# A change to a kernel

A Trainium2 kernel in raw Bass. Each change is traced through the code before it is run; then its result is given, and at the end why.

## The inputs

From the reference program:

~~~python
D_MODEL = 1024
BATCH = 1
SEQ = 1024
DEPTH = 1
HEAD_DIM = 64
N_Q_HEADS = D_MODEL // HEAD_DIM
N_KV_HEADS = 2
GQA_GROUP = N_Q_HEADS // N_KV_HEADS
WINDOW = 128
ATTN_WIDTH = N_Q_HEADS * HEAD_DIM
KV_WIDTH = N_KV_HEADS * HEAD_DIM
N_BUCKETS = 32
MAX_DISTANCE = 128
SGU_WIDTH = D_MODEL
SGU_GROUPS = 8
SGU_GROUP_DIM = SGU_WIDTH // SGU_GROUPS
CHUNK = 128
N_BRANCHES = 2
EPS = 1e-6
NEG_INF = -1e30
SPLITS = (ATTN_WIDTH, KV_WIDTH, KV_WIDTH, ATTN_WIDTH, SGU_WIDTH, SGU_WIDTH, SGU_WIDTH, D_MODEL, D_MODEL)
IN_COLS = 2 * ATTN_WIDTH + 2 * KV_WIDTH + 3 * SGU_WIDTH + N_BRANCHES * D_MODEL
kernel_name = "hybrid_swa_sink_gmlp_gated_block"
_drawn_inputs = setup_inputs
def setup_inputs(seed: int = 0) -> dict:
    key = jax.random.key(seed)
    ks = jax.random.split(key, 16)
    f32 = jnp.float32
    nrm = lambda k, shape, s: jax.random.normal(k, shape, f32) * s
    return {
        "x": nrm(ks[0], (BATCH, SEQ, D_MODEL), 1.0),
        "rel_bias": nrm(ks[1], (N_BUCKETS, N_Q_HEADS), 0.5),
        "pre_norm": 1.0 + nrm(ks[2], (DEPTH, D_MODEL), 0.05),
        "post_norm": 1.0 + nrm(ks[3], (DEPTH, D_MODEL), 0.05),
        "w_in": nrm(ks[4], (DEPTH, D_MODEL, IN_COLS), D_MODEL ** -0.5),
        "sinks": nrm(ks[5], (DEPTH, N_Q_HEADS), 0.5),
        "sgu_ln_g": 1.0 + nrm(ks[6], (DEPTH, SGU_WIDTH), 0.05),
        "sgu_ln_b": nrm(ks[7], (DEPTH, SGU_WIDTH), 0.02),
        "w_spatial": nrm(ks[8], (DEPTH, SGU_GROUPS, CHUNK, CHUNK), CHUNK ** -0.5),
        "b_spatial": 1.0 + nrm(ks[9], (DEPTH, SGU_GROUPS, CHUNK), 0.1),
        "w_branch_a": nrm(ks[10], (DEPTH, ATTN_WIDTH, D_MODEL), ATTN_WIDTH ** -0.5),
        "w_branch_b": nrm(ks[11], (DEPTH, SGU_WIDTH, D_MODEL), SGU_WIDTH ** -0.5),
        "w_out": nrm(ks[12], (DEPTH, D_MODEL, D_MODEL), D_MODEL ** -0.5),
    }
def setup_inputs(seed=0):
    import zlib
    import numpy as np
    out = dict(_drawn_inputs(seed))
    spreads = {}
    factors = {'sinks': 8.0, 'sgu_ln_g': 2.929, 'sgu_ln_b': 7.314}
    for name, (base, spread) in spreads.items():
        noise = np.random.default_rng([zlib.crc32(name.encode()), seed]).standard_normal(out[name].shape)
        drawn = base * np.exp(spread * noise) if base else spread * noise
        out[name] = __import__('jax').numpy.asarray(drawn.astype(out[name].dtype))
    for name, factor in factors.items():
        out[name] = (out[name] * factor).astype(out[name].dtype)
    return out
~~~

## The kernel

This version passes the check below. Parts that the changes do not touch are left out, as marked.

~~~python
import numpy as np
import concourse.bass as bass
from concourse import mybir
from contextlib import ExitStack
P = 128
D_MODEL = 1024
SEQ = 1024
HEAD_DIM = 64
N_HEADS = D_MODEL // HEAD_DIM
N_KV = 2
KT = D_MODEL // P
NT = SEQ // P
HALF = 512
N_BUCKETS = 32
MAX_DISTANCE = 128
WINDOW = 128
EPS = 1e-6
NEG_INF = -1e30
HEAD_PAIRS = N_HEADS // 2
BIAS_ROW = 3 * P
SINK_W = P + 1
WARM_UP = 24
# ... lines 23 to 30 stand in the diff
GA_COL = V_COL + N_KV * HEAD_DIM
U_COL = GA_COL + D_MODEL
VB_COL = U_COL + D_MODEL
GB_COL = VB_COL + D_MODEL
MGA_COL = GB_COL + D_MODEL
MGB_COL = MGA_COL + D_MODEL
FIRST_U, PAIRS = 16, 24
U_ORDER = (0, 4, 1, 5, 2, 6, 3, 7)
LEFT = {1: 0, 2: 1, 6: 2, 7: 3, 5: 4, 3: 5, 4: 6}
RIGHT = {1: 0, 2: 1, 6: 2, 7: 3, 5: 4, 4: 5, 3: 6}
STEPS = (2, 6, 7, 5, 1, 3, 4)
ORDER = (1, 2, 7, 4, 6, 5, 3)
BRANCH_A, BRANCH_B, OUTPUT = 0, 1, 2
OUT_ROWS = (4, 5, 6, 7, 0, 1, 2, 3)
def phase(st, x):
    return 7 * st + ORDER.index(x)
def unit(st, x, i):
    return 4 * phase(st, x) + i + 1
def kind(n):
# ... lines 50 to 85 left out
def build(nc, x, rel_bias, pre_norm, post_norm, w_in, sinks, sgu_ln_g, sgu_ln_b,
# ... lines 87 to 97 left out
    mix_d = nc.dram_tensor("mix_d", [KT, P, SEQ], f32)
    bmat_d = nc.dram_tensor("bmat_d", [P, KT * P], f32)
    ht_d = nc.dram_tensor("ht_d", [KT, P, SEQ], f32)
    k_d = nc.dram_tensor("k_d", [2, P, SEQ], i32)
    ta_d = nc.dram_tensor("ta_d", [KT, P, SEQ], f32)
    tb_d = nc.dram_tensor("tb_d", [KT, P, SEQ], f32)
    ga_d = nc.dram_tensor("ga_d", [KT, P, SEQ], f32)
    gb_d = nc.dram_tensor("gb_d", [KT, P, SEQ], f32)
# ... lines 106 to 108 left out
    with ExitStack() as ctx:
        def sb(name, shape, dt=f32, scope=ctx):
            return scope.enter_context(nc.sbuf_tensor(name, shape, dt))
        def sem(name):
            return ctx.enter_context(nc.semaphore(name))
        ident = sb("ident", [P, P])
        before = sb("before", [P, P])
        neg_half = sb("neg_half", [P, 1])
        ssq = sb("ssq", [P, 2])
        msq = sb("msq", [P, 2])
# ... lines 119 to 124 left out
        pre_col = sb("pre_col", [P, KT])
# ... lines 126 to 128 left out
        g_col = sb("g_col", [P, KT])
        b_col = sb("b_col", [P, KT])
# ... lines 131 to 134 left out
        with ExitStack() as s_pairs:
# ... lines 136 to 143 left out
            with ExitStack() as s0:
                b12 = sb("b12", [P, 2 * OPW], f32r, s0)
                ws_st = sb("ws_st", [P, KT * 2 * P], f32r, s0)
                x_both = sb("x_both", [P, 2 * D_MODEL], f32, s0)
                mix_b = [sb(f"mix_b{b}", [P, KT * P], f32, s0) for b in range(2)]
                pre_b = sb("pre_b", [P, D_MODEL], f32, s0)
                wsp = sb("wsp", [P, KT * P], f32, s0)
# ... lines 151 to 185 left out
        ps_t = ctx.enter_context(nc.psum_tensor("ps_t", [P, 1024], f32))
        ps_m = ctx.enter_context(nc.psum_tensor("ps_m", [P, 1024], f32))
        ps_s, ps_p = ps_t[:, 0:512], ps_t[:, 512:768]
        ps_a = (acc[0][:, 0:HALF], acc[0][:, HALF:1024])
        ps_b, ps_c = acc[1][:, 0:HALF], acc[1][:, HALF:1024]
        bank_a = (ps_t[:, 0:HALF], ps_t[:, HALF:1024], ps_m[:, 0:HALF], ps_m[:, HALF:1024])
# ... lines 192 to 194 left out
        pre_in, x0_bs_in, wsp_in = sem("pre_in"), sem("x0_bs_in"), sem("wsp_in")
        small_in, bias_out, skew_out = sem("small_in"), sem("bias_out"), sem("skew_out")
        made = sem("made")
        ssq_ok, msq_ok, rstd_ok, h_ok, tr_done = sem("ssq_ok"), sem("msq_ok"), sem("rstd_ok"), sem("h_ok"), sem("tr_done")
        hs_hi, hs_lo, hc_ok = sem("hs_hi"), sem("hs_lo"), sem("hc_ok")
        x0_tr = sem("x0_tr")
# ... lines 201 to 203 left out
        unit_done = sem("unit_done")
        gelu_ok = [sem(f"gelu_ok{b}") for b in range(2)]
        act_made, dve_made, rw_done, bmat_ok, bmat_out = (
            sem("act_made"), sem("dve_made"), sem("rw_done"), sem("bmat_ok"), sem("bmat_out"))
# ... lines 208 to 255 left out
            return mv[:, bass.ds(2 * 2 * OPW + k * 1024, 1024)]
        def vb_lo_tile(k):
            return mv[:, bass.ds(2 * 2 * OPW + 8192 + k * 1024, 1024)]
        e1 = (ev[:, 0:HALF], ev[:, HALF:2 * HALF])
        e2 = (ev[:, 2 * HALF:3 * HALF], ev[:, 3 * HALF:4 * HALF])
        v_buf = (ev[:, 0:1024], ev[:, 1024:2048])
        junk, junk_0 = c12[:, :].bitcast(bf16), c22[:, :].bitcast(bf16)
        hc = (sums[:, 0:1024], sums[:, 1024:2048])
        land = (raw[0][:, :], raw[1][:, :], raw[2][:, :], ev[:, 1024:2048])
        VN = 5 * HALF
        vn_hi, vn_lo = w_hi[:, VN:VN + 1024], w_lo[:, VN:VN + 1024]
        k_w, v_w = slice(0, 1024), slice(1024, 2048)
        ws4 = ws_st[:, :].rearrange("p (g x t) -> p g x t", g=KT, x=2)
        x_b = (x_both[:, 0:D_MODEL], x_both[:, D_MODEL:2 * D_MODEL])
        h_buf = (pre_b[:, :], wsp[:, :], raw[2][:, :], raw[0][:, :], raw[1][:, :], pre_b[:, :], wsp[:, :], raw[0][:, :])
        t_tmp = (sums[:, :], x_both[:, :])
        k_tmp = (q_st[0], q_st[1])
        bias_row, rel_t = c22[0:N_HEADS, 0:BIAS_ROW], c22[0:N_HEADS, BIAS_ROW:BIAS_ROW + N_BUCKETS]
# ... lines 274 to 280 stand in the diff
            return slice(blk % 4 * 2 + h, blk % 4 * 2 + h + 1)
        def neg_w(blk, h):
            c = (blk % 2 * 2 + h) * SINK_W
            return neg_s[:, c:c + SINK_W]
        bmat = ub[:, 3072:4096]
        m_buf = [ub[:, i % 2 * 1024:(i % 2 + 1) * 1024] for i in range(KT - 1)] + [sums[:, 0:1024]]
        tt_buf = [ub[:, 2048:3072]] * (KT - 1) + [sums[:, 1024:2048]]
        acc_q = {11: acc_a[:, 0:OPW], 22: acc_a[:, OPW:2 * OPW], 12: acc_b[:, 0:OPW], 21: acc_b[:, OPW:2 * OPW]}
        w_q = {11: w_a[:, 0:OPW], 12: w_a[:, OPW:2 * OPW], 21: w_b[:, 0:OPW], 22: w_b[:, OPW:2 * OPW]}
        g_q = {11: g_a[:, 0:OPW], 21: g_a[:, OPW:2 * OPW], 22: g_b[:, 0:OPW], 12: g_b[:, OPW:2 * OPW]}
        tb_q = {11: tb[0][:, :], 21: tb[1][:, :], 22: tb[0][:, :], 12: tb[1][:, :]}
        out_junk = [tb[1][:, b * HALF:(b + 1) * HALF] for b in range(4)]
        x_r = [(w_a, w_b)[r // 4][:, (r % 4) * 1024:(r % 4 + 1) * 1024] for r in range(NT)]
        def left_q(st):
            if st == BRANCH_B:
                return {11: w_q[22], 21: w_q[11], 12: w_q[21], 22: w_q[12]}
            return w_q if st == BRANCH_A else {11: acc_q[11], 12: acc_q[21], 21: acc_q[12], 22: acc_q[22]}
        def right_q(st):
# ... lines 299 to 318 left out
        def k3(buf):
            return buf.rearrange("p (k s) -> p k s", k=KT)
        def h_dst(x, half, t):
            base = h_part(4 * half, t)[:, bass.ds(x * OPW, OPW)]
            return base.rearrange("p (k s) -> p k s", k=4)[:, :, bass.ds((t % 4) * P, P)]
        def first_raw(n):
            return raw[(L_PAIR + 2 * n) % 3]
        def second_raw(n):
            return raw[(L_PAIR + 2 * n + 1) % 3]
        def wait_raw(eng, load):
            eng.wait_ge(raw_in[load % 3], raw_count(load))
        def attention_at(n, s):
            if not 1 <= n <= FIRST_U:
                return None
            return (n - 1) // 2, s + (0 if n % 2 else 7)
        @block.sync
        def _(sp):
            def load_x(t):
                sp.dma_start(x_b[t % 2], x[0, bass.ds(t * P, P), :]).then_inc(x_in[t % 2], 16)
            def load_vb(k):
                if k >= 4:
# ... lines 340 to 346 stand in the diff
                sp.dma_start(mix_d[:, :, bass.ds(t * P, P)].rearrange("g p s -> p g s"),
                             k3(mix_b[t % 2][:, :])).then_inc(mix_out[t % 2], 16)
            def load_cols(load, src, col):
                sp.dma_start(raw[load % 3][:, :].rearrange("p (k c) -> p k c", c=P),
                             src[:, :, bass.ds(col, P)]).then_inc(raw_in[load % 3], 16)
            sp.dma_start(x_b[0][:, 0:HALF], x[0, 0:P, 0:HALF]).then_inc(x0_bs_in, 16)
            sp.dma_start(pre8, pre_norm[0].rearrange("(k p) -> k p", p=P)).then_inc(small_in, 16)
            sp.dma_start(x_b[0][:, HALF:], x[0, 0:P, HALF:]).then_inc(x_in[0], 16)
            load_vb(0)
            load_x(1)
# ... lines 357 to 374 stand in the diff
            wait_vb_lo(sp, 4)
            load_cols(L_K, w_in_t, K_COL)
            wait_vb_lo(sp, 5)
            load_cols(L_V, w_in_t, V_COL)
            sp.wait_ge(bmat_ok, 1)
            sp.dma_start(bmat_d[:, :], wsp[:, :]).then_inc(bmat_out, 16)
            for t in range(4, NT):
                sp.wait_ge(tr_done, t)
                load_x(t)
                spill_h(t - 2)
                spill_mix(t - 4)
                if t == 6:
                    sp.wait_ge(made, MADE_BIAS)
                    sp.dma_start(bias_d[:, :], bias_row).then_inc(bias_out, 16)
                if t == 7:
                    sp.wait_ge(bias_out, 16)
                    sp.dma_start(skew_d[:, :, :], bass.AP(bias_d, 0, [[BIAS_ROW, N_HEADS], [0, P], [1, BIAS_ROW]])).then_inc(skew_out, 16)
            spill_h(NT - 2)
            spill_mix(NT - 4)
# ... lines 394 to 400 stand in the diff
                    sp.wait_ge(kvl_ok, i - 2)
                if i in (5, 6):
                    sp.wait_ge(t_ok, 4)
                if i == 7:
                    sp.wait_ge(t_ok, 8)
                sp.dma_start(h_buf[i], ht_d[bass.ds(i // 2 + 4 * (i % 2), 1), :, :].rearrange("a p s -> p (a s)")
                             ).then_inc(raw_in[L_H[i] % 3] if i in L_H else h_in[i % 5], 16)
            wait_vb_lo(sp, 6)
            for b in range(2):
                sp.wait_ge(hc_out[b], 16 * NT // 2)
            for i in range(5):
                load_h(i)
            spill_mix(NT - 3)
            for i in range(5, NT):
                load_h(i)
            def pair_source(n):
                if n < FIRST_U:
                    i = n // 2
# ... lines 419 to 476 left out
            def load_mix(i):
                if i >= KT:
                    return
                g = U_ORDER[i]
                if i == KT - 1:
# ... lines 482 to 536 left out
            for n in range(PAIRS):
                for s in range(7):
# ... lines 539 to 565 left out
                    if n == PAIRS - 1 and s == 0:
                        load_mix(KT - 1)
# ... lines 568 to 617 left out
                    sp.wait_ge(op_ok, j + 1)
                else:
                    sp.wait_ge(oy_ok, j + 2)
                y_store(OUT_ROWS[j], 0)
            sp.wait_ge(y_out, 16 * 2 * NT)
        @block.tensor
        def _(pe):
            def vb_mms(t, first, last):
                b = t % 2
                for m in range(first, last):
                    k, x, hf = m // 6, (0, 2, 1)[m % 6 // 2], m % 2
                    left = h_part(k, t)[:, bass.ds((OPW if x == 2 else 0) + (k % 4) * HALF + (t % 4) * P, P)]
                    right = (vb_lo_tile if x == 1 else vb_hi_tile)(k)[:, hf * HALF:(hf + 1) * HALF]
                    ins = nc.tensor.matmul(acc[b][:, hf * HALF:(hf + 1) * HALF], left, right, start=(m < 2), stop=(m >= 46),
                                           skip_group_check=True)
                return ins
            def transpose_x(t, half):
                pe.wait_ge(x0_bs_in if not t and not half else x_in[t], 16)
                for k in range(4 * half, 4 * half + 4):
# ... lines 637 to 643 stand in the diff
            def mix(t):
                pe.wait_ge(vnl_ok, t + 1)
                if t:
                    pe.wait_ge(mix_ok, t)
                else:
                    pe.wait_ge(bmat_ok, 1)
                pe.wait_ge(hc_ok, min(t + 3, NT) if t else 4)
                pe.wait_ge(hs_lo, (min(t + 3, NT) if t else 4) + 2)
                for g in range(KT):
                    c = slice(g * P, (g + 1) * P)
                    o = (ps_m, ps_t)[g // 4][:, g % 4 * 2 * P:(g % 4 + 1) * 2 * P]
                    nc.tensor.matmul(o, vn_hi[:, c], ws_st[:, g * 2 * P:(g + 1) * 2 * P], start=True, stop=False,
                                     skip_group_check=True)
# ... lines 657 to 668 stand in the diff
                    vb_mms(t, 8, 30)
                    mix(0)
                    vb_mms(t, 30, 48).then_inc(unit_done, 1)
                    return
                vb_mms(t, 0, 12)
                mix(t - 2)
                vb_mms(t, 12, 26)
                if t < NT - 1:
                    pe.wait_ge(mix_ok, t - 1)
                    pe.wait_ge(hc_ok, t + 1)
                    transpose_h(t + 1)
                vb_mms(t, 26, 48).then_inc(unit_done, 1)
            def vb_tile(t, k, first=0, last=3):
                for part in range(first, last):
                    if part < 2 and k in (0, 4):
                        pe.wait_ge((hs_hi, hs_lo)[part], XP.index((t, k // 4)) + 1)
                    if part == 0:
                        pe.wait_ge(vb_hi_ok, k + 1)
                    if part == 2:
                        wait_vb_lo(pe, k)
                    ins = vb_mms(t, 6 * k + 2 * part, 6 * k + 2 * part + 2)
                return ins
            def kv_mms(b, cols, first, last):
                for m in range(first, last):
# ... lines 693 to 695 left out
                    ins = nc.tensor.matmul(acc[b][:, hf * HALF:(hf + 1) * HALF], (w_lo if x == 2 else w_hi)[:, w], right,
                                           start=(m < 2), stop=(m >= 46), skip_group_check=True)
# ... lines 698 to 737 left out
            def product_mms(n, x, first, last):
# ... lines 739 to 741 left out
                for m in range(first, last):
# ... lines 743 to 745 left out
                    ins = nc.tensor.matmul(bank, (w_lo if y == 2 else w_hi)[:, left + k * P:left + (k + 1) * P],
                                           right[:, (OPW if y == 1 else 0) + k * HALF:(OPW if y == 1 else 0) + (k + 1) * HALF],
                                           start=(m == 0 and x in (1, 2, 7)), stop=(m == 11), skip_group_check=True)
                return ins
            def scores(p, blk):
# ... lines 751 to 759 left out
                for h in range(2):
                    for kbuf, a in ((k_hi, True), (k_lo, False)):
                        ins = nc.tensor.matmul(ps_s[:, h * 256 + lo:(h + 1) * 256], q_st[h][:, blk * P:(blk + 1) * P],
                                               kbuf[:, kc + lo:kc + 256], start=a, stop=not a, skip_group_check=True)
                ins.then_inc(scores_ok, 1)
            def transpose_p(p, blk):
# ... lines 766 to 769 left out
                for h in range(2):
                    ins = nc.tensor.transpose(ps_p[:, h * P:(h + 1) * P], prob[blk % 3][:, h * SINK_W:h * SINK_W + P],
                                              ident[:, :])
                ins.then_inc(pt_done, 1)
            def values(p, blk):
# ... lines 775 to 782 left out
                o = ps_m[:, (blk // 2 % 2) * 512:(blk // 2 % 2 + 1) * 512].rearrange(
                    "p (h c) -> p h c", h=2)[:, :, (blk % 2) * P:(blk % 2 + 1) * P]
                kbs = (0,) if blk == 0 else (0, 1)
                for kb in kbs:
                    v0 = (kb * NT + blk) * P
                    pt = (pt_pack, pt_prev)[kb]
                    for y in range(2):
                        ins = nc.tensor.matmul(o, v_st[:, v0:v0 + P], pt[blk % 2][:, y * 256:(y + 1) * 256].rearrange("p (h c) -> p h c", h=2),
                                               start=(kb == 0 and y == 0), stop=(kb == kbs[-1] and y == 1), skip_group_check=True)
# ... lines 792 to 806 left out
                    product_mms(n, x, 0, 12).then_inc(prod, 1)
            pe.wait_ge(dve_made, DVE_WARM)
            nc.tensor.matmul(acc[0][:, 0:P], before[:, :], before[:, :], start=True, stop=True)
            pe.wait_ge(made, MADE_IDENT)
            for _ in range(WARM_UP // 2):
                nc.tensor.transpose(acc[0][:, 0:P], ident[:, :], ident[:, :])
            pe.wait_ge(small_in, 16)
            nc.tensor.transpose(ps_m[:, 0:KT], pre8, ident[0:KT, 0:KT]).then_inc(x0_tr, 1)
            transpose_x(0, 0)
            transpose_x(0, 1)
            for _ in range(WARM_UP // 4):
                nc.tensor.transpose(acc[1][:, 0:P], ident[:, :], ident[:, :])
            vb_tile(0, 0, 0, 1)
            pe.wait_ge(dve_made, DVE_PRE)
            transpose_x(1, 0)
            transpose_x(1, 1)
            vb_tile(0, 0, 1, 3)
            vb_tile(1, 0)
# ... lines 825 to 854 stand in the diff
                vb_unit(t)
            pe.wait_ge(kvl_ok, 1)
            pe.wait_ge(dve_made, DVE_H + 1)
            pe.wait_ge(gelu_ok[0], NT // 2)
            kv_mms(0, k_w, 0, 12)
            mix(NT - 2)
            kv_mms(0, k_w, 12, 48).then_inc(k_done, 1)
            pe.wait_ge(kvl_ok, 2)
            pe.wait_ge(gelu_ok[1], NT // 2)
            kv_mms(1, v_w, 0, 12)
            mix(NT - 1)
            kv_mms(1, v_w, 12, 48).then_inc(v_done, 1)
            product(0, 1)
            product(0, 2)
            pe.wait_ge(mix_ok, NT)
            for t in range(NT):
                ins = nc.tensor.transpose(ps_m[:, t * P:(t + 1) * P], gate[0][:, t * P:(t + 1) * P], ident[:, :])
            ins.then_inc(vt_done, 1)
            for s in range(1, 7):
# ... lines 874 to 881 left out
            def square_unit(st, x, i):
# ... lines 883 to 909 left out
                for m in range(12):
# ... lines 911 to 916 left out
                    ins = nc.tensor.matmul(bank, l[:, c:c + P], r[:, (OPW if y == 1 else 0) + k * HALF:(OPW if y == 1 else 0) + (k + 1) * HALF],
                                           start=(m == 0 and x in (1, 2, 7)), stop=(m == 11), skip_group_check=True)
# ... lines 919 to 924 left out
        def _(act):
            def vb_hi(k):
                act.wait_ge(vb_in[k % 4], 16 * (k // 4 + 1))
                nc.scalar.activation(vb_hi_tile(k), land[k % 4], ACT.Copy).then_inc(vb_hi_ok, 1)
            def square_x(t):
                act.wait_ge(x_in[t % 2], 16 * (t // 2 + 1))
                if t == 0:
                    act.wait_ge(x0_bs_in, 16)
                if t == 2:
                    act.wait_ge(ssq_ok, 2)
                if t == 3:
                    act.wait_ge(ssq_ok, 3)
                nc.scalar.activation(junk if t else junk_0, x_b[t % 2], ACT.Square, accum_out=ssq[:, t % 2:t % 2 + 1]).then_inc(ssq_ok, 1)
            def xp_hi(t, half):
                act.wait_ge(x0_tr, 2 + 2 * t + half)
                act.wait_ge(dve_made, DVE_PRE)
                for k in range(4 * half, 4 * half + 4):
                    ins = nc.scalar.activation(h_dst(0, half, t)[:, k % 4, :], xp_ps[t][:, k * P:(k + 1) * P], ACT.Copy,
                                               scale=pre_col[:, k:k + 1])
                ins.then_inc(hs_hi, 1)
            def x_copy(t):
                act.wait_ge(hs_lo, XP.index((t, 1)) + 1)
# ... lines 947 to 958 stand in the diff
                if t >= 3:
                    h_copy(t)
            def h_copy(t):
                if t == 2:
# ... lines 963 to 969 stand in the diff
                scale = 1.0
                if t < 2:
                    act.wait_ge(rstd_ok, t + 1)
                    scale = rstd_x[:, t:t + 1]
                nc.scalar.activation(v_buf[t % 2], acc[t % 2][:, :], ACT.Gelu, scale=scale).then_inc(gelu_ok[t % 2], 1)
            def mix_copy(t):
                act.wait_ge(mix_done, t + 1)
                if t >= 2:
                    act.wait_ge(mix_out[t % 2], 16 * (t // 2))
                for q, ps in enumerate((ps_m, ps_t)):
                    ins = nc.scalar.activation(mix_b[t % 2][:, q * HALF:(q + 1) * HALF].rearrange("p (g t) -> p g t", g=4),
                                               ps[:, :].rearrange("p (g x t) -> p g x t", g=4, x=2)[:, :, 1, :], ACT.Copy)
                ins.then_inc(mix_lo_out, 1)
            def vn_split(t):
                act.wait_ge(vn_ok, t + 1)
                nc.scalar.activation(vn_hi, v_buf[t % 2], ACT.Copy).then_inc(vnh_ok, 1)
            def kv_hi(load, cols):
                wait_raw(act, load)
                nc.scalar.activation(w_hi[:, cols], raw[load % 3][:, :], ACT.Copy).then_inc(kvh_ok, 1)
            act.wait_ge(dve_made, DVE_WARM)
            nc.scalar.activation(msq_o[:, 0:1], before[:, 0:1], ACT.Copy)
            xp_hi(0, 0)
            vb_hi(0)
            xp_hi(0, 1)
            xp_hi(1, 0)
            vb_hi(1)
            xp_hi(1, 1)
            vb_hi(2)
            square_x(0)
            square_x(1)
            vb_hi(3)
            x_copy(0)
            vb_hi(4)
            x_copy(1)
# ... lines 1004 to 1015 stand in the diff
            gelu_v(1)
            h_again(1)
            h_hi(3)
            for t in range(2, NT):
                if 2 < t < NT - 1:
                    square_x(t + 1)
                mix_copy(t - 2)
                if 2 < t < NT - 1:
                    h_hi(t + 1)
                if t == 3:
                    kv_hi(L_K, k_w)
                if t == 4:
                    kv_hi(L_V, v_w)
                vn_split(t - 1)
                act.wait_ge(vnl_ok, t - 1)
                gelu_v(t)
            def t_hi(j):
                act.wait_ge(t_ok, 4 * j + 4)
                act.wait_ge(unit_done, NT)
                dst = mv[:, :].rearrange("p (o x k s) -> p o x k s", o=7, x=2, k=4)[:, 2:6, 0, j, :]
                nc.scalar.activation(dst, t_tmp[j % 2].rearrange("p (o s) -> p o s", o=4), ACT.Copy).then_inc(thi_ok, 1)
            def left_hi(n, first):
                if n >= PAIRS:
                    return
                if first == 1:
# ... lines 1041 to 1045 left out
                    nc.scalar.activation(w_hi[:, 0:1024], first_raw(n)[:, :], ACT.Copy).then_inc(whi_ok, 1)
                if first == 6:
# ... lines 1048 to 1052 left out
                    nc.scalar.activation(w_hi[:, 1024:2048], sums[:, 0:1024], ACT.Copy).then_inc(whi_ok, 1)
                if first == 5:
# ... lines 1055 to 1059 left out
                    nc.scalar.activation(w_hi[:, 2048:3072], sums[:, 1024:2048], ACT.Copy).then_inc(whi_ok, 1)
                if first == 4:
# ... lines 1062 to 1064 left out
                    nc.scalar.activation(w_hi[:, 3072:3584], second_raw(n)[:, HALF:1024], ACT.Copy).then_inc(whi_ok, 1)
            def evict_1(n):
# ... lines 1067 to 1077 left out
                nc.scalar.activation(e1[n % 2], ps_a[n % 2], ACT.Copy).then_inc(ev_ok, 1)
            def evict_2(n):
# ... lines 1080 to 1088 left out
                nc.scalar.activation(e2[n % 2], ps_a[n % 2], ACT.Copy).then_inc(ev_ok, 1)
            def evict_4(n):
# ... lines 1091 to 1101 left out
                nc.scalar.activation(c22[:, :], ps_a[n % 2], ACT.Copy).then_inc(ev_ok, 1)
            def q_hi(n, half):
# ... lines 1104 to 1115 left out
                nc.scalar.activation(q_st[0][0:64, cols], src[0:64, :], ACT.Copy)
                nc.scalar.activation(q_st[1][64:128, cols], src[64:128, :], ACT.Copy).then_inc(qh_ok, 1)
# ... lines 1118 to 1155 left out
            def u_tanh(n, half):
                i = n - FIRST_U
                if half == 1:
                    act.wait_ge(c22_ok, n + 1)
                    if i == KT - 1:
# ... lines 1161 to 1171 left out
            def left_hi_square(f):
# ... lines 1173 to 1183 left out
                nc.scalar.activation(left[f % 2][:, 0:OPW], left_src(st, x), ACT.Copy).then_inc(lh_ok, 1)
            def right_hi_square(f):
# ... lines 1186 to 1195 left out
                nc.scalar.activation(right[f % 2][:, 0:OPW], right_src(st, x), ACT.Copy).then_inc(rh_ok, 1)
            def evict_square(st, x, i):
# ... lines 1198 to 1200 left out
                nc.scalar.activation(tile(dst, i), src, ACT.Copy).then_inc(ok, 1)
# ... lines 1202 to 1213 left out
            def scale_out(j):
# ... lines 1215 to 1218 left out
                nc.scalar.activation(part, part, ACT.Copy, scale=rstd_o[:, r:r + 1]).then_inc(os_ok, 1)
            def v_hi(d):
                for kv, buf in ((0, v_st), (1, v_tmp)):
                    ins = nc.scalar.activation(
                        buf[:, :].rearrange("p (c t x d) -> p c t x d", c=2, t=NT, x=2)[:, d, :, 0, :],
                        gate[1 - d][:, :].rearrange("p (t v d) -> p t v d", t=NT, v=N_KV)[:, :, kv, :], ACT.Copy)
# ... lines 1225 to 1236 left out
            def norm(p, blk):
                act.wait_ge(inv_ok, 8 * p + blk + 1)
                for h in range(2):
                    w = prob[blk % 3][:, h * SINK_W:h * SINK_W + P]
                    ins = nc.scalar.activation(w, w, ACT.Copy, scale=inv_den[:, head(blk, h)])
                ins.then_inc(prob_ok, 1)
            def attend(p, k):
# ... lines 1244 to 1247 left out
                if k >= 7 and k % 2:
# ... lines 1249 to 1253 left out
                    o = ps_m[:, (g % 2) * 512:(g % 2 + 1) * 512]
                    nc.scalar.activation(o_tmp[g % 2][0:64, :], o[64:128, 0:256], ACT.Copy)
                    nc.scalar.activation(o_tmp[g % 2][64:128, :], o[0:64, 256:512], ACT.Copy).then_inc(otmp_ok, 1)
# ... lines 1257 to 1310 left out
            nc.scalar.activation(k_tmp[0][:, :], acc[0][:, :], ACT.Copy).then_inc(khi_ok, 1)
# ... lines 1312 to 1314 left out
            nc.scalar.activation(gate[0][:, :], acc[1][:, :], ACT.Copy, scale=0.25).then_inc(vf_ok, 1)
# ... lines 1316 to 1319 left out
            nc.scalar.activation(gate[1][:, :], ps_m[:, :], ACT.Copy).then_inc(vs_ok, 1)
# ... lines 1321 to 1359 left out
        def _(pool):
            def rsqrt_h(t):
                pool.wait_ge(msq_ok, t + 1)
                dst = (rstd if t >= 2 else rstd_x)[:, t % 2:t % 2 + 1]
                nc.gpsimd.tensor_tensor(dst, msq[:, t % 2:t % 2 + 1], neg_half[:, :], ALU.pow).then_inc(rstd_ok, 1)
                if t < 2:
                    pool.wait_ge(rstd_ok, t + 1)
                    pool.wait_ge(dve_made, DVE_WARM)
                    nc.gpsimd.tensor_scalar(r_rows[t], before[:, :], dst, 1.0, ALU.mult, ALU.mult).then_inc(made, 1)
# ... lines 1369 to 1378 left out
            nc.gpsimd.memset(ident[:, :], 0.0).then_inc(pool_own, 1)
            pool.wait_ge(pool_own, 2)
            nc.gpsimd.affine_select(out=ident[:, :], in_=ident[:, :], compare_op=ALU.not_equal, fill=1.0, base=0,
                                    pattern=[[-1, P]], channel_multiplier=1).then_inc(made, 1)
# ... lines 1383 to 1385 left out
            nc.gpsimd.affine_select(out=k3(wsp[:, :]), in_=k3(wsp[:, :]), compare_op=ALU.is_ge, fill=0.0,
                                    base=0, pattern=[[0, KT], [-1, P]], channel_multiplier=1).then_inc(made, 1)
            pool.wait_ge(dve_made, DVE_WARM)
            nc.gpsimd.tensor_scalar(ones, before[:, 0:P], 1.0, 1.0, ALU.mult, ALU.mult).then_inc(made, 1)
# ... lines 1390 to 1393 left out
            for t in range(2, NT):
# ... lines 1395 to 1402 left out
                if t < 6:
# ... lines 1404 to 1408 left out
                    if t == 5:
                        ins.then_inc(made, 1)
# ... lines 1411 to 1415 left out
                if t == 5:
                    pool.wait_ge(made, MADE_ONES)
                    nc.gpsimd.memset(before[:, :], 1.0).then_inc(pool_own, 1)
                    pool.wait_ge(pool_own, 5)
                    nc.gpsimd.affine_select(out=before[:, :], in_=before[:, :], compare_op=ALU.is_ge, fill=0.0,
                                            base=-1, pattern=[[1, P]], channel_multiplier=-1).then_inc(made, 1)
# ... lines 1422 to 1507 left out
            for n in range(PAIRS):
                for s in range(7):
                    at = attention_at(n, s)
                    if at:
                        attend(*at)
                    after(n, s)
            for f in range(21):
                st, x = f // 7, ORDER[f % 7]
                if 1 <= f < 20 and split_by_pool(f + 1):
                    left_lo_square(f + 1)
            rsqrt_out(0)
            for j in range(1, NT - 1):
                rsqrt_out(j)
                add_x(j - 1)
            add_x(NT - 2)
            rsqrt_out(NT - 1)
        @block.vector
        def _(dve):
# ... lines 1526 to 1535 stand in the diff
                dve.wait_ge(hs_hi, XP.index((t, half)) + 1)
                for k in range(4 * half, 4 * half + 4):
                    ins = nc.vector.scalar_tensor_tensor(out=h_dst(1, half, t)[:, k % 4, :], in0=xp_ps[t][:, k * P:(k + 1) * P],
                                                         scalar=pre_col[:, k:k + 1], in1=h_dst(0, half, t)[:, k % 4, :].bitcast(f32),
                                                         op0=ALU.mult, op1=ALU.subtract)
                ins.then_inc(hs_lo, 1)
            def norm_x(t):
                dve.wait_ge(hc_ok, t + 1)
                dve.wait_ge(tr_done, t + 1)
                for k in range(KT):
# ... lines 1546 to 1554 stand in the diff
                ins.then_inc(dve_made, 1)
            def h_lo(t):
                dve.wait_ge(hs_hi, t + 3)
                if t >= 3:
                    dve.wait_ge(hc_ok, t + 1)
                for half in range(2):
                    ins = nc.vector.tensor_tensor(h_dst(1, half, t), k3(ps_t[:, :])[:, 4 * half:4 * half + 4, :],
                                                  h_dst(0, half, t).bitcast(f32), ALU.subtract)
                ins.then_inc(hs_lo, 1)
            def mix_read(t):
                dve.wait_ge(mix_lo_out, t + 1)
                for q, ps in enumerate((ps_m, ps_t)):
                    part = mix_b[t % 2][:, q * HALF:(q + 1) * HALF].rearrange("p (g t) -> p g t", g=4)
                    ins = nc.vector.tensor_tensor(part, ps[:, :].rearrange("p (g x t) -> p g x t", g=4, x=2)[:, :, 0, :], part, ALU.add)
                ins.then_inc(mix_ok, 1)
            def ln_stats(t):
                dve.wait_ge(gelu_ok[t % 2], t // 2 + 1)
                for hf in range(2):
                    ins = nc.vector.bn_stats(bn6[:, 6 * hf:6 * hf + 6], v_buf[t % 2][:, hf * HALF:(hf + 1) * HALF])
                own.link(ins)
                own.link(nc.vector.bn_aggr(mean_var[:, :], bn6[:, :].rearrange("p (a s) -> p a s", s=6)))
                nc.vector.tensor_scalar(var_eps[:, :], mean_var[:, 1:2], EPS, None, ALU.add).then_inc(var_ok, 1)
# ... lines 1577 to 1583 left out
            def row_weights():
                dve.wait_ge(rw_done, 1)
                dve.wait_ge(x0_bs_in, 32)
                dve.wait_ge(small_in, 80)
                for g in range(KT):
                    c = slice(g * P, (g + 1) * P)
                    ins = nc.vector.scalar_tensor_tensor(out=wsp[:, c], in0=ps_m[:, c], scalar=b_col[:, g:g + 1], in1=wsp[:, c],
                                                         op0=ALU.mult, op1=ALU.add)
                ins.then_inc(bmat_ok, 1)
            def t_sums(j):
# ... lines 1594 to 1602 left out
                if j == 1:
                    dve.wait_ge(tr_done, NT + 1)
# ... lines 1605 to 1666 left out
            def attend(p, k):
                if k == 0:
                    if p == 0:
                        dve.wait_ge(made, MADE_BEFORE)
# ... lines 1671 to 1698 left out
                if k >= 7 and k % 2:
# ... lines 1700 to 1702 left out
                    o = ps_m[:, (g % 2) * 512:(g % 2 + 1) * 512]
# ... lines 1704 to 1706 left out
            def u_mix(n):
# ... lines 1708 to 1715 left out
                nc.vector.scalar_tensor_tensor(out=k3(m), in0=k3(m), scalar=g_col[:, g:g + 1],
                                               in1=bmat[:, None, g * P:(g + 1) * P].to_broadcast([P, KT, P]),
# ... lines 1718 to 1973 left out
                        q_lo(n, 1)
                    if kind(n) == "U":
                        u_mul(n, 1)
                    c_21(n)
                    if kind(n) == "U":
                        u_gate(n, 1)
            nc.vector.memset(before[:, :], 1.0).then_inc(dve_made, 1)
            dve.wait_ge(x0_tr, 1)
            nc.vector.tensor_copy(pre_col[:, :], ps_m[:, 0:KT]).then_inc(dve_made, 1)
            dve.wait_ge(dve_made, DVE_PRE)
            xp_lo(0, 0)
            vb_lo(0)
            xp_lo(0, 1)
            xp_lo(1, 0)
            vb_lo(1)
            xp_lo(1, 1)
            vb_lo(2)
            mean_sq(0)
# ... lines 1992 to 2014 stand in the diff
            h_lo(3)
            for t in range(2, NT):
                ln_stats(t - 1)
                if 2 < t < NT - 1:
                    mean_sq(t + 1)
                    norm_h(t + 1)
                mix_read(t - 2)
                ln_apply(t - 1)
                if 2 < t < NT - 1:
                    h_lo(t + 1)
            t_sums(0)
            t_sums(1)
            ln_stats(NT - 1)
            ln_apply(NT - 1)
            t_lo(0)
            mix_read(NT - 2)
            t_sums(2)
            t_lo(1)
# ... lines 2033 to 2081 left out
~~~

## The check

Each version is built for the chip and then run in the instruction-level simulator with its race detector on. The run must end, and the outputs must be finite and agree with the reference within bounds. A version can fail by a data race, a semaphore race, a deadlock, NaN or inf, wrong values, a read of memory that it has not written, or a refusal by the build. The simulator fills memory that was never written with NaN and refuses most reads of bytes that still belong to an earlier tile.

## Change 1, to the kernel above

~~~diff
--- before.py
+++ after.py
@@ -23,8 +23,8 @@
 OPW = 4 * HALF
 MADE_IDENT, MADE_R, MADE_WSP, MADE_ONES, MADE_BIAS, MADE_BEFORE = 1, 3, 4, 5, 6, 7
 XP = ((0, 0), (0, 1), (1, 0), (1, 1))
-DVE_WARM, DVE_PRE, DVE_WSL, DVE_H = 1, 2, 3, 4
-ACT_WSH, ACT_H = 1, 2
+DVE_WARM, DVE_PRE, DVE_X, DVE_H, DVE_WSL = 1, 2, 3, 5, 6
+ACT_H, ACT_WSH = 1, 2
 Q_COL = 0
 K_COL = Q_COL + D_MODEL
 V_COL = K_COL + N_KV * HEAD_DIM
@@ -274,7 +274,7 @@
         ones = b12[:, 0:P]
         pre8 = ev[0:KT, 0:P]
         r_rows = [ev[:, (b + 1) * P:(b + 2) * P] for b in range(2)]
-        r_cols = [ps_t[:, b * HALF:b * HALF + P] for b in range(2)]
+        r_cols = [ps_m[:, b * HALF:b * HALF + P] for b in range(2)]
         xp_ps = (ps_t, ps_m)
         S1h, S2h = slice(0, HALF), slice(HALF, 2 * HALF)
         def head(blk, h):
@@ -340,7 +340,10 @@
                     wait_vb_lo(sp, k - 4)
                 sp.dma_start(land[k % 4], w_in_t[:, k, VB_COL:VB_COL + D_MODEL]).then_inc(vb_in[k % 4], 16)
             def spill_h(t):
-                sp.wait_ge(hc_ok if t >= 2 else h_ok, t + 1)
+                if t < 2:
+                    sp.wait_ge(dve_made, DVE_X + t)
+                else:
+                    sp.wait_ge(hc_ok, t + 1)
                 sp.dma_start(ht_d[:, :, bass.ds(t * P, P)].rearrange("k p s -> p k s"), k3(hc[t % 2])).then_inc(hc_out[t % 2], 16)
             def spill_mix(t):
                 sp.wait_ge(mix_ok, t + 1)
@@ -357,18 +360,19 @@
             for k in range(1, 6):
                 load_vb(k)
             sp.dma_start(pre_b[:, :], pre_norm[0:1, :].to_broadcast([P, D_MODEL])).then_inc(pre_in, 16)
+            sp.wait_ge(ssq_ok, 2)
+            sp.wait_ge(x0_tr, 5)
+            load_x(2)
             sp.dma_start(wsp[:, :].rearrange("p (g s) -> p g s", g=KT),
                          w_spatial[0].rearrange("g t s -> t g s")).then_inc(wsp_in, 16)
             load_vb(6)
             load_vb(7)
-            sp.wait_ge(tr_done, 2)
+            load_x(3)
             sp.dma_start(sink_b[:, :], sinks[0:1, :].to_broadcast([P, N_HEADS])).then_inc(small_in, 16)
             sp.dma_start(rel_t, rel_bias.rearrange("b h -> h b"), allow_slow_non_contiguous=True).then_inc(small_in, 16)
             sp.dma_start(g_col[:, :], sgu_ln_g[0].rearrange("(g p) -> p g", p=P), allow_slow_non_contiguous=True).then_inc(small_in, 16)
             sp.dma_start(b_col[:, :], sgu_ln_b[0].rearrange("(g p) -> p g", p=P), allow_slow_non_contiguous=True).then_inc(small_in, 16)
-            load_x(2)
-            load_x(3)
-            sp.wait_ge(tr_done, 3)
+            sp.wait_ge(tr_done, 4)
             sp.dma_start(wsp[:, :], b_spatial.rearrange("a g t -> a (g t)").to_broadcast([P, KT * P])).then_inc(x0_bs_in, 16)
             spill_h(0)
             spill_h(1)
@@ -394,7 +398,7 @@
             spill_h(NT - 1)
             def load_h(i):
                 if i == 0:
-                    sp.wait_ge(h_ok, NT)
+                    sp.wait_ge(h_ok, NT - 2)
                 if i == 1:
                     sp.wait_ge(bmat_out, 16)
                 if i in (3, 4):
@@ -637,7 +641,7 @@
                     ins = nc.tensor.transpose(xp_ps[t][:, k * P:(k + 1) * P], x_b[t][:, k * P:(k + 1) * P], ident[:, :])
                 ins.then_inc(x0_tr, 1)
             def transpose_h(t):
-                pe.wait_ge(h_ok, t + 1)
+                pe.wait_ge(h_ok, t - 1)
                 for k in range(KT):
                     ins = nc.tensor.transpose(ps_t[:, k * P:(k + 1) * P], x_b[t % 2][:, k * P:(k + 1) * P], ident[:, :])
                 ins.then_inc(tr_done, 1)
@@ -657,12 +661,21 @@
                     ins = nc.tensor.matmul(o[:, 0:P], vn_lo[:, c], ws_st[:, g * 2 * P:g * 2 * P + P], start=False, stop=True,
                                            skip_group_check=True)
                 ins.then_inc(mix_done, 1)
+            def row_sums():
+                pe.wait_ge(dve_made, DVE_WSL)
+                pe.wait_ge(made, MADE_ONES)
+                for q in range(2):
+                    for y in range(2):
+                        ins = nc.tensor.matmul(ps_m[:, q * HALF:(q + 1) * HALF].rearrange("p (g t) -> p g t", g=4), ones,
+                                               ws4[:, 4 * q:4 * q + 4, y, :], start=(y == 0), stop=(y == 1), skip_group_check=True)
+                ins.then_inc(rw_done, 1)
             def vb_unit(t):
                 pe.wait_ge(hs_lo, t + 3)
                 if t >= 2:
                     pe.wait_ge(gelu_ok[t % 2], t // 2)
                 if t == 2:
                     vb_mms(t, 0, 8)
+                    row_sums()
                     pe.wait_ge(hc_ok, t + 1)
                     pe.wait_ge(hs_lo, t + 3)
                     transpose_h(t + 1)
@@ -825,30 +838,23 @@
             for k in range(1, 4):
                 vb_tile(0, k)
                 vb_tile(1, k)
-            pe.wait_ge(made, MADE_R)
-            pe.wait_ge(hc_ok, 1)
-            for b in range(2):
-                nc.tensor.transpose(r_cols[b], r_rows[b], ident[:, :]).then_inc(tr_done, 1)
             vb_tile(0, 4)
             vb_tile(1, 4)
             vb_tile(0, 5)
+            pe.wait_ge(made, MADE_R)
             pe.wait_ge(hc_ok, 2)
+            for b in range(2):
+                nc.tensor.transpose(r_cols[b], r_rows[b], ident[:, :]).then_inc(tr_done, 1)
+            vb_tile(0, 6)
+            transpose_h(2)
+            vb_tile(0, 7).then_inc(unit_done, 1)
+            vb_tile(1, 5)
+            pe.wait_ge(dve_made, DVE_X + 1)
             pe.wait_ge(made, MADE_WSP)
             for g in range(KT):
                 c = slice(g * P, (g + 1) * P)
                 ins = nc.tensor.transpose(ps_m[:, c], wsp[:, c], ident[:, :])
             ins.then_inc(tr_done, 1)
-            vb_tile(0, 6)
-            transpose_h(2)
-            vb_tile(0, 7).then_inc(unit_done, 1)
-            vb_tile(1, 5)
-            pe.wait_ge(dve_made, DVE_WSL)
-            pe.wait_ge(made, MADE_ONES)
-            for q in range(2):
-                for y in range(2):
-                    ins = nc.tensor.matmul(ps_m[:, q * HALF:(q + 1) * HALF].rearrange("p (g t) -> p g t", g=4), ones,
-                                           ws4[:, 4 * q:4 * q + 4, y, :], start=(y == 0), stop=(y == 1), skip_group_check=True)
-            ins.then_inc(rw_done, 1)
             vb_tile(1, 6)
             vb_tile(1, 7).then_inc(unit_done, 1)
             for t in range(2, NT):
@@ -947,12 +953,12 @@
                 nc.scalar.activation(hc[t], xp_ps[t][:, :], ACT.Copy).then_inc(hc_ok, 1)
             def h_again(t):
                 act.wait_ge(unit_done, t + 1)
-                act.wait_ge(h_ok, t + 1)
+                act.wait_ge(dve_made, DVE_X + t)
                 for half in range(2):
                     ins = nc.scalar.activation(h_dst(0, half, t), k3(hc[t])[:, 4 * half:4 * half + 4, :], ACT.Copy)
                 ins.then_inc(act_made, 1)
             def h_hi(t):
-                act.wait_ge(tr_done, t + 2)
+                act.wait_ge(tr_done, 3 if t == 2 else t + 2)
                 for half in range(2):
                     ins = nc.scalar.activation(h_dst(0, half, t), k3(ps_t[:, :])[:, 4 * half:4 * half + 4, :], ACT.Copy)
                 ins.then_inc(hs_hi, 1)
@@ -963,7 +969,7 @@
                     act.wait_ge(hs_lo, t + 3)
                 act.wait_ge(hc_out[t % 2], 16 * (t // 2))
                 if t < 4:
-                    act.wait_ge(dve_made, DVE_H + t - 2)
+                    act.wait_ge(dve_made, (DVE_H, DVE_WSL + 1)[t - 2])
                 nc.scalar.activation(hc[t % 2], ps_t[:, :], ACT.Copy).then_inc(hc_ok, 1)
             def gelu_v(t):
                 act.wait_ge(unit_done, t + 1)
@@ -1004,12 +1010,12 @@
             for k in range(5, KT):
                 vb_hi(k)
             square_x(2)
+            h_hi(2)
             square_x(3)
-            act.wait_ge(tr_done, 3)
-            nc.scalar.activation(ws4[:, :, 0, :], ps_m[:, :].rearrange("p (g t) -> p g t", g=KT), ACT.Copy).then_inc(act_made, 1)
-            h_hi(2)
             gelu_v(0)
             h_again(0)
+            act.wait_ge(tr_done, 4)
+            nc.scalar.activation(ws4[:, :, 0, :], ps_m[:, :].rearrange("p (g t) -> p g t", g=KT), ACT.Copy).then_inc(act_made, 1)
             h_copy(2)
             vn_split(0)
             wait_vb_lo(act, 7)
@@ -1526,10 +1532,14 @@
             own = Chain(dve, dve_own)
             def mean_sq(t):
                 dve.wait_ge(ssq_ok, t + 1)
+                if t in (2, 3):
+                    dve.wait_ge(rstd_ok, t - 1)
                 nc.vector.tensor_scalar(msq[:, t % 2:t % 2 + 1], ssq[:, t % 2:t % 2 + 1], 1.0 / D_MODEL, EPS, ALU.mult, ALU.add).then_inc(msq_ok, 1)
             def norm_h(t):
                 b = t % 2
                 dve.wait_ge(rstd_ok, t + 1)
+                if t == 2:
+                    dve.wait_ge(pre_in, 16)
                 nc.vector.scalar_tensor_tensor(out=x_b[b], in0=x_b[b], scalar=rstd[:, b:b + 1],
                                                in1=pre_b[:, :], op0=ALU.mult, op1=ALU.mult).then_inc(h_ok, 1)
             def xp_lo(t, half):
@@ -1546,9 +1556,9 @@
                     part = hc[t][:, k * P:(k + 1) * P]
                     ins = nc.vector.scalar_tensor_tensor(out=part, in0=part, scalar=pre_col[:, k:k + 1], in1=r_cols[t],
                                                          op0=ALU.mult, op1=ALU.mult)
-                ins.then_inc(h_ok, 1)
+                ins.then_inc(dve_made, 1)
             def lo_again(t):
-                dve.wait_ge(act_made, ACT_H + t)
+                dve.wait_ge(act_made, (ACT_H, ACT_WSH + 1)[t])
                 for half in range(2):
                     ins = nc.vector.tensor_tensor(h_dst(1, half, t), k3(hc[t])[:, 4 * half:4 * half + 4, :],
                                                   h_dst(0, half, t).bitcast(f32), ALU.subtract)
@@ -1992,23 +2002,22 @@
             mean_sq(1)
             vb_lo(3)
             vb_lo(4)
-            norm_x(0)
             vb_lo(5)
-            norm_x(1)
             mean_sq(2)
-            dve.wait_ge(pre_in, 16)
             norm_h(2)
             vb_lo(6)
             vb_lo(7)
+            norm_x(0)
+            norm_x(1)
+            h_lo(2)
+            mean_sq(3)
+            norm_h(3)
+            ln_stats(0)
+            lo_again(0)
             dve.wait_ge(act_made, ACT_WSH)
             ws4f = ws_st[:, :].bitcast(f32).rearrange("p (g x t) -> p g x t", g=KT, x=2)
             nc.vector.tensor_tensor(ws4[:, :, 1, :], ps_m[:, :].rearrange("p (g t) -> p g t", g=KT),
                                     ws4f[:, :, 0, :], ALU.subtract).then_inc(dve_made, 1)
-            mean_sq(3)
-            norm_h(3)
-            h_lo(2)
-            ln_stats(0)
-            lo_again(0)
             ln_apply(0)
             row_weights()
             lo_again(1)
~~~

### Trace

1. Hunks in order.
 - Constants: DVE_X=3, DVE_H=5, DVE_WSL=6; ACT_H=1, ACT_WSH=2.
 - `r_cols` moves from `ps_t` to `ps_m`, one column block per bank.
 - `spill_h` for t<2 waits on `dve_made`.
 - SP: `load_x(2)` goes ahead of the `wsp` load and `load_x(3)` after `load_vb(7)`; the b_spatial load waits for `tr_done` 4.
 - `load_h(0)` waits `h_ok` 6, and `transpose_h` waits `h_ok` t-1.
 - `row_sums` moves into `vb_unit(2)`; the r and `wsp` transposes move on PE.
 - ACT: `h_again`, `h_hi` and `h_copy` get new thresholds, and the ws copy comes after `h_again(0)`.
 - DVE: `mean_sq` gains a wait, `pre_in` goes into `norm_h(2)`, `norm_x` increments `dve_made`, `lo_again` gets new thresholds, and the order changes.

2. `dve_made` recount. The memset gives 1, `pre_col` 2, `norm_x(0)` 3, `norm_x(1)` 4, `lo_again(0)` 5, ws low 6 and `lo_again(1)` 7. DVE_X, DVE_H and DVE_WSL agree. `h_copy(2)` waits 5 and `h_copy(3)` waits 7, each after the `lo_again` that reads the `hc` half being overwritten.

3. PE still has `pe.wait_ge(dve_made, DVE_H + 1)` before `kv_mms`. That was `lo_again(1)` and is now only 6, the ws low part. Can the k products read the old low half of tile 1? `vb_unit(3)` calls `transpose_h(4)` after `pe.wait_ge(hc_ok, t + 1)`, which is 4. `hc_ok` reaches 4 through `h_copy(3)`, and that waited for `dve_made` 7. PE is therefore ordered behind `lo_again(1)` long before the k unit. The weakened wait does no harm.

4. `act_made` recount: `h_again(0)` 1, ws high 2, `h_again(1)` 3. `lo_again` waits (1, 3), and the ws subtract waits 2.

5. `tr_done` recount: r transposes 1 and 2, `transpose_h(2)` 3, `wsp` 4, `transpose_h(3)` 5, `transpose_h(7)` 9. `h_hi(2)` waits 3, and the others wait t+2. `load_x(4)` waits 4, after `transpose_h(2)` read `x_b[0]`. `load_x(5)` waits 5. The b_spatial overwrite of `wsp` waits 4. The `NT + 1` wait still means tile 7.

6. `h_ok` now counts only tiles 2 to 7: `norm_h(2)` gives 1 and `norm_h(7)` gives 6. `transpose_h(2)` waits 1 and `transpose_h(7)` waits 6. `load_h(0)` overwrites `pre_b` at 6, after the last reader.

7. SP used to hold back `load_x(2)` and `load_x(3)` by `tr_done` 2. `ssq_ok` 2 covers both squares. `x0_tr` 5 (`pre8` 1, four halves 2 to 5) covers the transposes of both x buffers. The same waits put PE beyond its `small_in` 16 and `x_in` 16 waits before more increments come. `rel_t` lies in `c22`, which `junk_0` also covers; `square_x(0)` is done at `ssq_ok` 2.

8. The removed wait also implied that `mean_sq(0)` and `mean_sq(1)` had read `ssq`. Can `square_x(2)` overwrite `ssq[:, 0:1]` too early? ACT runs `vb_hi(7)` first, which waits `vb_in[3]` 32. That DMA is issued after `wait_vb_lo(sp, 3)`. DVE runs `mean_sq(0)`, `mean_sq(1)`, then `vb_lo(3)`, and the VectorE queue is strict FIFO by the Trainium skill's PSUM page. The chain orders both reads before `square_x(2)` and `square_x(3)`. The body of `wait_vb_lo` is left out; its name and its uses elsewhere give the meaning taken here.

9. `msq` reuse: `mean_sq(2)` overwrites column 0 after `rstd_ok` 1, `mean_sq(3)` column 1 after `rstd_ok` 2. Those are exactly the Pool reads of tiles 0 and 1, replacing what `norm_x` implied.

10. `r_cols` in `ps_m`. Earlier contents are the transposed x tile 1. PE waits `hc_ok` 2, so `x_copy(1)` is done, and that waited `hs_lo` 4, so `xp_lo(1, 1)` is done. `norm_x(0)` may read bank 0 while PE writes bank 1; these are distinct banks. The `wsp` transposes overwrite both banks only after `dve_made` 4, when both `norm_x` calls have finished. `transpose_h(2)` writes `ps_t`, free at `hc_ok` 2 as well. `norm_x` has one PSUM tensor input, `r_cols`; `hc` is SBUF.

11. `r_rows` share `ev` with `v_buf[0]`. `gelu_v(0)` waits `unit_done` 1, which PE signals after the r transposes.

12. `ps_m` after the `wsp` transposes: the ACT copy waits `tr_done` 4, the DVE subtract waits `act_made` 2, and `row_sums` waits `dve_made` 6. `row_weights` waits `rw_done`, and `mix(0)` waits `bmat_ok`. Every reader and writer pair is chained. `start=(y == 0)` opens each bank of its own, so the clearing rule is met.

13. `ones` is `b12[:, 0:P]` and is now read later. Can an h tile land there first? The body of `h_part` is left out; if `b12` is one of its buffers, tile 2 or 3 would use columns from 256 or 384, since `(t % 4) * P` is the offset. Tile 4 is the first later one at column 0, and `h_hi(4)` needs `transpose_h(4)`, which PE issues after `row_sums`.

14. Deadlock walk. `norm_h(2)` needs `square_x(2)`, which needs `vb_hi(7)`, which needs `load_vb(7)`, which needs `vb_lo(3)`, earlier on DVE. PE then does `vb_tile(0, 5)` (`vb_lo(5)` is before `mean_sq(2)`), the r transposes, `vb_tile(0, 6)` and `transpose_h(2)`. ACT reaches `h_hi(2)`, so `h_lo(2)` follows on DVE. `square_x(3)` needs `load_x(3)`, which SP issues before `tr_done` 4. `gelu_v(0)` and `h_again(0)` need `unit_done` 1 and `dve_made` 3, both reached. The ws copy needs PE's `wsp` transposes, which need only `dve_made` 4 and Pool's mask.

15. `vb_unit(2)` needs `gelu_ok[0]` 1 and `hs_lo` 5, both before `row_sums`. `row_sums` needs `dve_made` 6, which follows the ws copy. `h_copy(2)` needs `hc_out[0]` 16 from `spill_h(0)`, which waits `tr_done` 4 and `dve_made` 3. `row_weights` gets b_spatial from the same point. No cycle shows. Part of Pool's loop and `ln_apply` are left out.

16. Data of tiles 0 and 1: `h_again(1)` waits `unit_done` 2 and `dve_made` 4; `spill_h(1)` waits 4. `norm_h(2)` waits `pre_in` 16, and `norm_h(3)` follows it. No unwritten read appears.

17. Weighing. The riskiest new access is the early `square_x(2)` write of `ssq`, closed by `wait_vb_lo(sp, k - 4)` ahead of the vb load that ACT waits for. Next is the weakened `DVE_H + 1`, closed by `hc_ok` 4. All counters agree with their new order, so a pass is expected, with some doubt left to the unseen Pool and `ln_apply` lines.

Verdict before the run: it passes the check (chance of passing: 86 in 100).

### Result

The version passed the check.

## Why change 1 passed

A near version failed with a data race:

~~~text
RaceCondition: Single-core race (core 0)
WRITE(msq) without proper synchronization with prior op READ(msq) which is Pool instruction #9, but this WRITE is only synchronized with Pool instructions through #8.
Prior Instruction I-7838 :  PL TensorTensor wait:S[msq_ok]>=1 out=[dt.float32@rstd_x_set:[[2, 128], [1, 1]]] in=[dt.float32@msq_set:[[2, 128], [1, 1]], dt.float32@neg_half_set:[[1, 128], [1, 1]]] op=AluOpType.pow  update:S[rstd_ok]++1
[cut]
~~~

From that version to this one:

~~~diff
--- before.py
+++ after.py
@@ -373,5 +373,5 @@
             sp.dma_start(g_col[:, :], sgu_ln_g[0].rearrange("(g p) -> p g", p=P), allow_slow_non_contiguous=True).then_inc(small_in, 16)
             sp.dma_start(b_col[:, :], sgu_ln_b[0].rearrange("(g p) -> p g", p=P), allow_slow_non_contiguous=True).then_inc(small_in, 16)
-            sp.wait_ge(tr_done, 3)
+            sp.wait_ge(tr_done, 4)
             sp.dma_start(wsp[:, :], b_spatial.rearrange("a g t -> a (g t)").to_broadcast([P, KT * P])).then_inc(x0_bs_in, 16)
             spill_h(0)
@@ -662,4 +662,12 @@
                                            skip_group_check=True)
                 ins.then_inc(mix_done, 1)
+            def row_sums():
+                pe.wait_ge(dve_made, DVE_WSL)
+                pe.wait_ge(made, MADE_ONES)
+                for q in range(2):
+                    for y in range(2):
+                        ins = nc.tensor.matmul(ps_m[:, q * HALF:(q + 1) * HALF].rearrange("p (g t) -> p g t", g=4), ones,
+                                               ws4[:, 4 * q:4 * q + 4, y, :], start=(y == 0), stop=(y == 1), skip_group_check=True)
+                ins.then_inc(rw_done, 1)
             def vb_unit(t):
                 pe.wait_ge(hs_lo, t + 3)
@@ -668,4 +676,5 @@
                 if t == 2:
                     vb_mms(t, 0, 8)
+                    row_sums()
                     pe.wait_ge(hc_ok, t + 1)
                     pe.wait_ge(hs_lo, t + 3)
@@ -848,11 +857,4 @@
             ins.then_inc(tr_done, 1)
             vb_tile(1, 6)
-            pe.wait_ge(dve_made, DVE_WSL)
-            pe.wait_ge(made, MADE_ONES)
-            for q in range(2):
-                for y in range(2):
-                    ins = nc.tensor.matmul(ps_m[:, q * HALF:(q + 1) * HALF].rearrange("p (g t) -> p g t", g=4), ones,
-                                           ws4[:, 4 * q:4 * q + 4, y, :], start=(y == 0), stop=(y == 1), skip_group_check=True)
-            ins.then_inc(rw_done, 1)
             vb_tile(1, 7).then_inc(unit_done, 1)
             for t in range(2, NT):
@@ -1531,4 +1533,6 @@
             def mean_sq(t):
                 dve.wait_ge(ssq_ok, t + 1)
+                if t in (2, 3):
+                    dve.wait_ge(rstd_ok, t - 1)
                 nc.vector.tensor_scalar(msq[:, t % 2:t % 2 + 1], ssq[:, t % 2:t % 2 + 1], 1.0 / D_MODEL, EPS, ALU.mult, ALU.add).then_inc(msq_ok, 1)
             def norm_h(t):
~~~

The easiest place to break was `msq`. `mean_sq(0)` writes column 0 and Pool's `rsqrt_h(0)` reads it. `mean_sq(2)` then writes the same column, since `t % 2` is 0.

In the old kernel `norm_x(0)` stood before `mean_sq(2)` on the Vector queue. It waited for `tr_done` 1, PE's transpose waited for `made` 3 (`MADE_R`), and Pool gave that only after its own `rstd_ok` wait. The change moves both `norm_x` calls behind `mean_sq(2)`, so that chain is gone. `ssq_ok` 3 shows that ScalarE has squared tile 2, not that Pool has read `msq`.

The new `dve.wait_ge(rstd_ok, t - 1)` restores the order: 1 for t = 2, and `rstd_ok` is the increment of the Pool instruction that reads `msq`.

The near version lacks those two lines; its other differences, the place of `row_sums` and the `tr_done` count on SP, do not touch `msq` or put a wait before `mean_sq(2)`. Its message names the prior read as I-7838, the Pool TensorTensor with `wait:S[msq_ok]>=1` and output in `rstd_x`, which is `rsqrt_h(0)`. The later write is cut from the message, but the code identifies it: `mean_sq(1)` writes column 1, so the first overwrite of column 0 is `mean_sq(2)`. It is synchronised only through Pool #8 while the read is #9.

The deciding rule comes from the message and the code: an overwrite on one engine needs a wait that covers another engine's earlier read.

On a chip. No chip run of this version is shown, and a pass in the simulator leaves that open.

The trace in hindsight. Step 9 decided it: it pairs the new `rstd_ok` waits with Pool's reads of `msq`.

Step 9 is false in part: "replacing what `norm_x` implied" holds for `mean_sq(2)`. `norm_x(0)` and `norm_x(1)` still precede `mean_sq(3)`, and the `tr_done` 2 wait in `norm_x(1)` already covers Pool's second read.

Step 14's "need only `dve_made` 4 and Pool's mask" does not spell out that PE must first pass `transpose_h(2)`, `vb_tile(0, 7)` and `vb_tile(1, 5)`; `dve_made` 4 already covers their waits.

Step 17 ranked the early `ssq` write as riskiest; the near run failed on `msq`.

Steps 8, 13 and 15 rested on left-out lines (`wait_vb_lo`, `h_part`, Pool's loop, `ln_apply`). The pass settles those doubts for the simulator only.

To carry over. When a consumer is moved behind a later write to a double-buffered scalar column, list the cross-engine reads that its waits used to cover. Check that a wait that covers each such read now stands before the overwrite.
